# A change to a kernel

A Trainium2 kernel in raw Bass. Each change is traced through the code before it is run; then its result is given, and at the end why.

## The inputs

From the reference program:

~~~python
D_MODEL = 1024
BATCH = 1
SEQ = 256
DEPTH = 1
HEAD_DIM = 64
MIX_WIDTH = D_MODEL
RWKV_WIDTH = MIX_WIDTH // 2
MOBA_WIDTH = MIX_WIDTH - RWKV_WIDTH
RWKV_HEADS = RWKV_WIDTH // HEAD_DIM
MOBA_HEADS = MOBA_WIDTH // HEAD_DIM
DECAY_LORA = max(32, int(round(1.8 * D_MODEL ** 0.5 / 32)) * 32)
AAA_LORA = max(32, int(round(1.8 * D_MODEL ** 0.5 / 32)) * 32)
GATE_LORA = max(32, int(round(0.6 * D_MODEL ** 0.8 / 32)) * 32)
RWKV_LN_EPS = 64e-5
RWKV_PROJ = 3 * RWKV_WIDTH + DECAY_LORA + AAA_LORA + GATE_LORA
MOBA_PROJ = 3 * MOBA_WIDTH
IN_COLS = RWKV_PROJ + MOBA_PROJ
MOBA_BLOCK = 256
MOBA_TOPK = 3
MOBA_QUERY_CHUNK = 16
N_EXPERTS = 32
TOP_K = 4
D_FF = D_MODEL
SWIGLU_LIMIT = 7.0
SWIGLU_ALPHA = 1.702
EXPERT_ROWS = 128
NORM_EPS = 1e-6
N_MIXERS = 2
N_MEM = 256
MEM_HEADS = 4
MEM_HD = 64
SB_HEADS = 12
SB_HD = 64
SB_BLOCK = 128
HG_HEADS = 6
HG_DK = 128
HG_DV = 128
HG_CHUNK = 64
D_FF_2 = 4 * D_MODEL
D_MIX = SB_HEADS * SB_HD + MEM_HEADS * MEM_HD
LN_EPS = 1e-5
def setup_inputs(seed=0):
    out = dict(first_inputs(seed))
    for name, value in second_inputs(seed + 1).items():
        if name != "x":
            out[name + "_2"] = value
    return out
def setup_inputs(seed=0):
    import zlib
    import numpy as np
    out = dict(_drawn_inputs(seed))
    spreads = {}
    factors = {'norm1_g': 3.438,
     'rwkv_w_up': 8.0,
     'rwkv_k_k': 25.269,
     'rwkv_k_a': 3.539,
     'rwkv_ln_g': 18.589,
     'rwkv_ln_b': 45.591,
     'q_norm_g': 8.0,
     'k_norm_g': 8.0,
     'b_router': 30.878,
     'b_gate_up': 62.231,
     'b_down': 64.0,
     'ln_ffn_b_2': 2.782,
     'norm2_g': 4.894}
    for name, (base, spread) in spreads.items():
        noise = np.random.default_rng([zlib.crc32(name.encode()), seed]).standard_normal(out[name].shape)
        drawn = base * np.exp(spread * noise) if base else spread * noise
        out[name] = __import__('jax').numpy.asarray(drawn.astype(out[name].dtype))
    for name, factor in factors.items():
        out[name] = (out[name] * factor).astype(out[name].dtype)
    return out
~~~

## The kernel

This version passes the check below. Parts that the changes do not touch are left out, as marked.

~~~python
from contextlib import ExitStack
import math
import numpy as np
import concourse.bass as bass
from concourse import mybir
F32 = mybir.dt.float32
I32 = mybir.dt.int32
ALU = mybir.AluOpType
ACT = mybir.ActivationFunctionType
AX = mybir.AxisListType
P = 128
D = 1024
T = 256
KT = D // P
TT = T // P
HD = 64
RW = 512
RT = RW // P
# ... lines 19 to 27 left out
ALPHA = 2.0 ** 0.25
CAP = 64
RING = 8
PRO_RING = 4
# ... lines 32 to 39 left out
ROW = {}
_r = 0
for _name, _n in [("b_ada", 48), ("c", 8), ("norm1_g", 8), ("norm2_g", 8), ("mu", 15), ("w0", 4), ("a0", 4),
                  ("k_k", 4), ("k_a", 4), ("r_k", 4), ("ln_g", 4), ("ln_b", 4), ("qn", 1), ("kn", 1)]:
    ROW[_name] = _r
    _r += _n
N_ROWS = _r
ROW2 = {"lnm_g": N_ROWS, "lnm_b": N_ROWS + 8, "lnf_g": N_ROWS + 16, "lnf_b": N_ROWS + 24}
N_ROWS2 = 32
# ... lines 49 to 64 stand in the diff
}
class Chain:
    def __init__(self, eng, sem):
        self.eng, self.sem, self.n = eng, sem, 0
    def add(self, ins):
        self.n += 1
        ins.then_inc(self.sem, 1)
    def wait(self):
        self.eng.wait_ge(self.sem, self.n)
    def link(self, ins):
        self.add(ins)
        self.wait()
def build(nc, a, out):
    ctx = ExitStack()
    with ctx:
        def sb(name, shape, dt=F32):
            return ctx.enter_context(nc.sbuf_tensor(name, shape, dt))
        sems = {}
        def S(name):
            if name not in sems:
                sems[name] = ctx.enter_context(nc.semaphore(name))
            return sems[name]
        passed = {e: 0 for e in MILESTONES}
        def mark(name):
            e = next(e for e in MILESTONES if name in MILESTONES[e])
            assert MILESTONES[e][passed[e]] == name, (e, name)
            passed[e] += 1
            return S(f"{e}_milestones"), 1
        def at(name):
            e = next(e for e in MILESTONES if name in MILESTONES[e])
            return S(f"{e}_milestones"), MILESTONES[e].index(name) + 1
        ring = sb("ring", [P, RING, SLOT])
        ident = sb("ident", [P, P])
        ones = sb("ones", [P, P])
        blk = sb("blk", [P, P])
# ... lines 100 to 106 left out
        vmem = sb("vmem", [P, 2, T])
        sb_neg = sb("sb_neg", [P, 3 * P])
        mask_b = sb("mask_b", [P, 2 * P])
        mask_k = sb("mask_k", [P, 2 * P])
        lvl_c = sb("lvl_c", [P, 6, HD])
# ... lines 112 to 117 stand in the diff
        id4 = sb("id4", [P, E_N])
        mods = sb("mods", [P, 48])
        sc1 = sb("sc1", [P, KT])
        sc2 = sb("sc2", [P, KT])
        sigc = sb("sigc", [P, KT])
        rstd = sb("rstd", [P, T])
        small = sb("small", [P, 64])
# ... lines 125 to 145 left out
        yT = sb("yT", [P, KT, T])
        work = sb("work", [P, 6560])
        psum = ctx.enter_context(nc.psum_tensor("psum", [P, 8, 512], F32))
        def B(i):
            return psum[:, i, :]
        ws = ring[:, PRO_RING:RING, :].rearrange("p a b -> p (a b)")
        def view(base, off, shape):
            n = int(np.prod(shape))
            v = base[:, off:off + n]
            if len(shape) == 1:
                return v
            names = "abcd"[:len(shape)]
            kw = {names[i]: shape[i] for i in range(len(shape))}
            return v.rearrange(f"p ({' '.join(names)}) -> p {' '.join(names)}", **kw)
        hT_f = hT[:, :, :].rearrange("p a b -> p (a b)")
        tok_f = tok[:, :, :].rearrange("p a b -> p (a b)")
        work_f = work[:, :]
# ... lines 163 to 172 left out
        gT = view(ws, 11008, [RT, T])
        q_cum = view(ws, 12032, [RT, T])
        sg = view(ws, 13056, [RT, T])
        kk = view(ws, 14080, [RT, T])
        k2 = view(ws, 15104, [RT, T])
        praw = [view(work_f, 0, [4, T + 1]), view(work_f, 1028, [4, T + 1])]
        qk = view(work_f, 2056, [8, T])
        vm = view(work_f, 4104, [TT, RW])
        s0 = view(work_f, 5128, [RT, HD])
        bonus = view(work_f, 5384, [RT, T])
        lvl = view(ws, 3840, [len(LEVELS), P])
        lvl0n = view(ws, 4736, [P])
        bc16 = view(ws, 3840, [16, HD])
        sc_p = view(work_f, 0, [2, 3 * P])
        pt_p = view(work_f, 768, [2, 3 * P])
        ktr = [view(ws, 0, [8, 2 * P]), view(ws, 12032, [8, 2 * P])]
        atr = [view(ws, 2048, [8, P]), view(ws, 14080, [8, P])]
        y_inv = [view(ws, 3072, [8, HD]), view(work_f, 4096, [8, HD])]
        rr, uu = view(ws, 9984, [8, HD]), view(ws, 10496, [8, HD])
        diag = [view(work_f, 1024 * c, [8, HD]) for c in range(2)]
        off = [view(work_f, 1024 * c + 512, [8, HD]) for c in range(2)]
        bt = [view(work_f, 2048 + 512 * c, [8, HD]) for c in range(2)]
# ... lines 195 to 200 stand in the diff
        b_down = view(work_f, 0, [D])[0:E_N, :]
        silc_t = sb("silc_t", [P, KT, 32])
        silc = silc_t[:, :, :]
        ada_sb = [view(ws, 8192 + 512 * i, [512]) for i in range(2)]
        ada_late = [view(tok_f, 512 * i, [512]) for i in range(2)]
        act = view(work_f, 2048, [4, 2, CAP])
        act_tm = view(work_f, 2560, [512])
        xe = view(work_f, 3072, [4, 2, CAP])
        ended = yT[0:1, 2:8, :].rearrange("p a b -> p (a b)").rearrange("p (g e) -> p g e", g=N_ITEM)
        x_tm = yT[:, 0:2, :].rearrange("p a b -> p (a b)")
        ye = view(work_f, 3584, [512])
        sel = view(work_f, 4096, [TT, CAP])
        selw = view(work_f, 4224, [TT, 2, CAP])
        selT = view(work_f, 4480, [T])
        gt = view(work_f, 4736, [512])
        ut = view(work_f, 5248, [512])
        sgm = view(work_f, 5760, [512])
        one_e = view(work_f, 6272, [CAP])
        bgu = view(hT_f, 0, [512])
        mem_tok = view(ws, 9984, [TT, D])
# ... lines 221 to 235 left out
        def bank2(i):
            return B(i).rearrange("p (a b) -> p a b", a=2)
# ... lines 238 to 242 left out
        def pro_slot(n):
            return (n + 2) % PRO_RING
        def slot8(s, n=512):
            return ring[:, s, 0:KT * n].rearrange("p (k n) -> p k n", k=KT)
# ... lines 247 to 256 left out
        def _(sp_):
            def load(dst, src, sem):
                nc.sync.dma_start(dst, src).then_inc(sem, 16)
            for n in range(N_PRO):
                if n >= PRO_RING:
                    sp_.wait_ge(S("halves_used"), 2 * (n - PRO_RING + 1))
# ... lines 263 to 293 left out
            sp_.wait_ge(*at("y_ready"))
            for m in range(RING):
                if m >= PRO_RING:
                    sp_.wait_ge(S("halves_used"), 2 * (N_PRO - PRO_RING + (m - PRO_RING) + 1))
# ... lines 298 to 358 left out
        def _(g):
# ... lines 360 to 381 left out
            ch.wait()
# ... lines 383 to 407 left out
            ch.wait()
# ... lines 409 to 415 left out
            ch.wait()
# ... lines 417 to 440 left out
        def _(pe):
# ... lines 442 to 460 left out
            def arrived(n):
                pe.wait_ge(S(f"pro_in{pro_slot(n)}"), 16 * (sum(pro_slot(x) == pro_slot(n) for x in range(n + 1))))
            pe.wait_ge(*at("silc_ready"))
            for n in range(5):
                if n < 4:
# ... lines 466 to 469 left out
                    for k in range(KT):
                        q = 32 * (k % 4)
                        last = mm(B([0, 4][n % 2])[q:q + 32, :], silc[:, k, :], w[:, k, :], start=k < 4, stop=k >= 4)
                        if k % 4 == 3:
                            last.then_inc(S("halves_used"), 1)
                if n >= 1:
                    m = n - 1
                    pe.wait_ge(S("ada_copied"), m + 1)
                    if m >= 2:
                        pe.wait_ge(S("ada_summed"), m - 1)
# ... lines 480 to 488 left out
            def proj(n, job):
# ... lines 490 to 492 left out
                for half in range(2):
                    if job >= 4:
                        pe.wait_ge(S("proj_copied"), job - 3)
                    bank = 1 + job % 4
# ... lines 497 to 506 left out
                    last.then_inc(S("halves_used"), 1)
# ... lines 508 to 540 left out
            mm(B(0), blk[:, :], kki[:, 512:1024], start=True, stop=True).then_inc(*mark("kkss"))
            for n in (8, 9):
                if n == 8:
                    pe.wait_ge(*at("g_copied"))
# ... lines 545 to 564 left out
            pe.wait_ge(*at("rk_ready"))
            bon = bonus.rearrange("p m t -> p (m t)")
            mm(B(7), blk[:, :], bon[:, 0:512], start=True, stop=True)
            mm(B(0), blk[:, :], bon[:, 512:1024], start=True, stop=True).then_inc(*mark("bonss"))
# ... lines 569 to 572 left out
            vm_rows(0, range(4, KT)).then_inc(S("halves_used"), 1)
            pe.wait_ge(*at("qk_inv"))
            qk_spread(0, 5)
            qk_spread(2, 6)
            pe.wait_ge(*at("bonus_ready"))
# ... lines 578 to 583 left out
            vm_rows(1, range(4, KT)).then_inc(S("halves_used"), 1)
# ... lines 585 to 591 left out
            pe.wait_ge(*at("biki_ready"))
# ... lines 593 to 597 left out
            last.then_inc(*mark("biki_turned"))
            def mem_kv_part(i):
# ... lines 600 to 612 left out
                if i % 2:
                    last.then_inc(S("halves_used"), 1)
            def ada_product(x, bank):
                n = 8 + x if x < 10 else 10 + x
                arrived(n)
                for k in range(KT):
                    q = 32 * (k % 4)
                    last = mm(B(bank)[q:q + 32, :], silc[:, k, :], slot8(pro_slot(n))[:, k, :],
                              start=k < 4, stop=k >= 4)
                    if k % 4 == 3:
                        last.then_inc(S("halves_used"), 1)
            def ada_turn(x, bank):
                pe.wait_ge(S("ada_copied"), x + 1)
                for j in range(4):
                    last = tr(B(bank)[:, j * P:(j + 1) * P], ada_late[x % 2][:, j * P:(j + 1) * P])
                last.then_inc(S("ada_turned"), 1)
# ... lines 629 to 716 left out
            def wkv_out(c):
                o = B(4)
                for q, par_, m, p0 in heads:
                    h = 2 * m + par_
                    mm(o[p0:p0 + HD, m * P:(m + 1) * P], vtok[:, c, h * HD:(h + 1) * HD], ktr[c][:, q, P:2 * P],
                       start=m == 0, stop=False, skip_group_check=True)
                    if c:
                        mm(o[p0:p0 + HD, m * P:(m + 1) * P], s0[p0:p0 + HD, m, :], kr[p0:p0 + HD, m, 1, 1, :],
                           start=False, stop=False, skip_group_check=True)
                if c == 0:
                    for q, par_, m, p0 in heads:
# ... lines 728 to 733 stand in the diff
                else:
                    pe.wait_ge(S("s0_ready"), 1)
                for q, par_, m, p0 in heads:
                    h = 2 * m + par_
                    o = B(2 + par_)[:, m * HD:(m + 1) * HD]
                    last = mm(o, ktr[c][:, q, 0:P], vtok[:, c, h * HD:(h + 1) * HD], start=True, stop=c == 0)
                    if c:
                        last = mm(o, kr[p0:p0 + HD, m, 1, 0, :], s0[p0:p0 + HD, m, :], start=False, stop=True)
                last.then_inc(S("r_done"), 1)
# ... lines 743 to 751 stand in the diff
                    for a0 in (0, HD):
# ... lines 753 to 758 stand in the diff
                for q in range(8):
                    last = mm(B(1)[HD:P, q * HD:(q + 1) * HD], off[c][0:HD, q, :], uu[0:HD, q, :],
                              start=True, stop=True)
                last.then_inc(S("w_done"), 1)
# ... lines 763 to 768 left out
                if c == 0:
                    for q, par_, m, p0 in heads:
                        h = 2 * m + par_
                        last = mm(B(6)[p0:p0 + HD, m * HD:(m + 1) * HD], bitok[:, h * HD:(h + 1) * HD], uu[:, q, :],
                                  start=False, stop=m == RT - 1, skip_group_check=True)
                    last.then_inc(S("send_done"), 1)
                for q, par_, m, p0 in heads:
# ... lines 776 to 816 stand in the diff
            last.then_inc(*mark("x2ss"))
            ada_product(10, 3)
            ada_product(11, 2)
            ada_turn(10, 3)
            ada_turn(11, 2)
            pe.wait_ge(*at("h2_ready"))
# ... lines 823 to 828 left out
            last.then_inc(*mark("logits"))
            for b in range(4):
                for jj in range(2):
                    for i in range(TT):
                        k = 2 * b + jj
                        last = tr(B(4 + b)[:, (i * 2 + jj) * P:(i * 2 + jj + 1) * P], hT[:, k, i * P:(i + 1) * P])
                last.then_inc(S("h2_turned"), 1)
            pe.wait_ge(*at("sel_mask"))
            pe.wait_ge(S("ada_summed"), 12)
# ... lines 838 to 842 left out
            last.then_inc(*mark("ranks"))
# ... lines 844 to 846 left out
            last.then_inc(*mark("wt_turned"))
# ... lines 848 to 867 left out
            def scatter():
                for c in range(4):
                    for h in range(2):
                        m = 4 * h + c
                        last = mm(bank2(4 + m // 2)[:, m % 2, :], ye[CAP * h:CAP * (h + 1), c * P:(c + 1) * P],
                                  selT[CAP * h:CAP * (h + 1), :], start=False, stop=False,
                                  skip_group_check=True)
# ... lines 875 to 969 left out
            def sb_sums(i):
                pe.wait_ge(S("sb_sp"), i + 1)
                for par_ in range(2):
                    b = 2 + 2 * (i % 2) + par_
                    mm(B(b)[:, 0:3 * P], neg_tri[:, :], sp[i % 2][:, par_, 0:3 * P], start=False, stop=False,
                       skip_group_check=True)
                    last = mm(B(b)[:, P:T], neg_ones[:, :], sp[i % 2][:, par_, T:3 * P], start=False, stop=True,
                              skip_group_check=True)
# ... lines 978 to 1154 left out
        def _(ac):
# ... lines 1156 to 1190 left out
            for n, b in enumerate((4, 6)):
                ac.wait_ge(S("x_turned"), b - 3)
                A(xT[:, 2 * (b - 4):2 * (b - 4) + 2, :], bank2(b), ACT.Copy).then_inc(S("xcopy_a"), 1)
                A(hT[:, 2 * (b - 4):2 * (b - 4) + 2, :], bank2(b), ACT.Square).then_inc(S("xsq_a"), 1)
# ... lines 1195 to 1199 left out
            A(rstd[:, :], B(3)[:, 0:T], ACT.Sqrt, bias=small[:, 0:1], scale=1.0 / D).then_inc(S("rs_ready"), 1)
            for n in range(4):
                ac.wait_ge(S("halves_used"), 2 * n + 2)
                if n >= 2:
                    ac.wait_ge(S("ada_turned"), n - 1)
                A(ada_sb[n % 2], B([0, 4][n % 2]), ACT.Copy).then_inc(S("ada_copied"), 1)
# ... lines 1206 to 1211 left out
            def proj_copies(dsts):
                nonlocal job
                for dst in dsts:
                    ac.wait_ge(S("halves_used"), 2 * 4 + job + 1)
# ... lines 1216 to 1232 left out
            for m in range(RT):
                last = A(sg[:, m, :], bank2(5 + m // 2)[:, m % 2, :], ACT.Sigmoid,
                         bias=par[:, ROW["w0"] + m:ROW["w0"] + m + 1])
            last.then_inc(*mark("sg_ready"))
            ac.wait_ge(*at("lora_a"))
            for m in range(RT):
                last = A(aT[:, m, :], bank2([7, 0][m // 2])[:, m % 2, :], ACT.Sigmoid,
                         bias=par[:, ROW["a0"] + m:ROW["a0"] + m + 1])
# ... lines 1241 to 1245 left out
            A(kif, kk, ACT.Square).then_inc(*mark("kksq"))
# ... lines 1247 to 1249 left out
            last.then_inc(*mark("g_copied"))
# ... lines 1251 to 1254 left out
            for j in range(4):
                ac.wait_ge(S("halves_used"), 2 * 4 + job + 1)
                A(qk[:, 2 * j:2 * j + 2, :], bank2(1 + job % 4), ACT.Copy)
                A(yT[:, 2 * j:2 * j + 2, :], bank2(1 + job % 4), ACT.Square).then_inc(S("proj_copied"), 1)
                job += 1
            ac.wait_ge(*at("q_ready"))
            ac.wait_ge(*at("kk_ready"))
# ... lines 1262 to 1265 left out
            A(ki, q4, ACT.Exp, scale=EXP_HALF).then_inc(*mark("decays"))
            ac.wait_ge(*at("fac_arg"))
            A(fac[:, :], fac[:, :], ACT.Exp, scale=-EXP_HALF).then_inc(*mark("fac_ready"))
            ac.wait_ge(*at("qkss"))
            A(rstd[0:16, :], B(5)[0:16, 0:T], ACT.Sqrt, bias=small[0:16, 0:1], scale=1.0 / HD).then_inc(*mark("qk_rs"))
            nc.scalar.preload_act_table_set('natural_log_exp_and_others')
            ac.wait_ge(S("halves_used"), 2 * 10 + 1)
            A(vm[:, 0, :], B(1), ACT.Copy).then_inc(S("proj_copied"), 1)
            def rwkv_tokens():
                ac.wait_ge(S("halves_used"), 2 * 10 + 2)
                A(vm[:, 1, :], B(4), ACT.Copy).then_inc(S("proj_copied"), 1)
                ac.wait_ge(*at("vturned"))
                A(vtok[:, 0, :], B(5), ACT.Copy)
                A(vtok[:, 1, :], B(6), ACT.Copy).then_inc(*mark("vtok_ready"))
                ac.wait_ge(*at("biki_turned"))
                A(bitok, B(3), ACT.Copy, scale=-1.0)
                A(kitok, B(4), ACT.Copy).then_inc(*mark("biki_tok"))
            def ada_copy(x, bank):
                ac.wait_ge(S("halves_used"), 2 * (8 + x if x < 10 else 10 + x) + 2)
                if x >= 6:
                    ac.wait_ge(S("ada_turned"), x - 1)
                A(ada_late[x % 2], B(bank), ACT.Copy).then_inc(S("ada_copied"), 1)
            for i in range(RT):
# ... lines 1289 to 1299 left out
                A(pt_p[:, 0, :], B(3)[:, 0:3 * P], ACT.Copy)
                A(pt_p[:, 1, :], B(4)[:, 0:3 * P], ACT.Copy).then_inc(S("moba_tc"), 1)
                ac.wait_ge(S("moba_o"), i + 1)
                A(yT[:, 4 + i, :], B(5)[:, 0:T], ACT.Copy).then_inc(S("moba_oc"), 1)
                if i % 2:
                    ac.wait_ge(S("halves_used"), 2 * 11 + i // 2 + 1)
                    A((km, vmem)[i // 2][:, :, :], bank2(6), ACT.Copy).then_inc(S("mem_kv"), 1)
            def q8(v, n=8):
                return v.rearrange("p (q t) -> p q t", q=n)
            for c in range(TT):
                ac.wait_ge(S("kk_scores"), c + 1)
                for par_ in range(2):
                    last = A(diag[c][:, 4 * par_:4 * par_ + 4, :], q8(B([0, 6][c] + par_)[:, 0:T], 4), ACT.Copy)
                last.then_inc(S("kk_out"), 1)
                for par_ in range(2):
                    last = A(off[c][0:HD, 4 * par_:4 * par_ + 4, :], q8(B([0, 6][c] + par_)[0:HD, T:2 * T], 4), ACT.Copy)
                last.then_inc(S("kk_out"), 1)
            lv = [(4, 5, 6), (0, 1, 7)]
            for l in range(1, 6):
                for c in range(TT):
                    ac.wait_ge(S(f"bt_used{c}"), l)
# ... lines 1321 to 1352 stand in the diff
            ac.wait_ge(*at("x2ss"))
            A(rstd[:, :], B(0)[:, 0:T], ACT.Sqrt, bias=small[:, 0:1], scale=1.0 / D).then_inc(S("rs_ready"), 1)
            ada_copy(10, 3)
            ada_copy(11, 2)
            ac.wait_ge(S("xn_ready"), 2)
            for k in range(KT):
                last = A(hT[:, k, :], hT[:, k, :], ACT.Identity, bias=mods[:, 24 + k:25 + k], scale=sc2[:, k:k + 1])
            last.then_inc(*mark("h2_ready"))
# ... lines 1361 to 1363 left out
            for b in (0, 2):
                ac.wait_ge(S("h2_turned"), b + 1)
                A(tok[:, :, 2 * b * P:(2 * b + 2) * P], B(4 + b).rearrange("p (i x) -> p i x", i=2),
                  ACT.Copy).then_inc(S("h2tok_a"), 1)
            ac.wait_ge(*at("sel_mask"))
            for i in range(TT):
                last = A(prob[:, i, :], logit[:, i, :], ACT.Exp, bias=small[:, 40 + i:41 + i])
            last.then_inc(*mark("prob_e"))
            def x_out(g):
                ac.wait_ge(S("e_gather"), g)
                A(by_four(x_tm), B(0).rearrange("p (q c) -> p q c", c=4), ACT.Copy).then_inc(S("e_xtm"), 1)
            def xe_out(g):
                ac.wait_ge(S("e_xturn"), g)
                A(xe.rearrange("p c h s -> p (c h s)"), B(0), ACT.Copy).then_inc(S("e_xe"), 1)
# ... lines 1378 to 1383 left out
            with ac.Fori(0, total) as g:
                ac.wait_ge(S("e_gate"), g + 1)
                A(sgm, gt, ACT.Sigmoid, scale=1.702).then_inc(S("e_sig"), 1)
                x_out(g + 2)
                ac.wait_ge(S("e_actturn"), g + 1)
                A(act.rearrange("p c h s -> p (c h s)"), B(3), ACT.Copy).then_inc(S("e_actT"), 1)
                xe_out(g + 2)
                ac.wait_ge(S("e_down"), g * 2 + 2)
                A(ye, B(3), ACT.Copy).then_inc(S("e_ye"), 1)
# ... lines 1393 to 1398 left out
            def lin_a(j, dst, scale):
                ac.wait_ge(S("lin_done"), j + 1)
                A(dst, bank2(j % 2), ACT.Copy, scale=scale).then_inc(S("lin_a"), 1)
            def stay(i):
# ... lines 1403 to 1409 left out
                A(e, e, ACT.Ln, bias=1.0).then_inc(S("sb_ln"), 1)
            def weights(i):
                ac.wait_ge(S("sb_d"), i + 1)
                d = dd[i][:, :, 0:3 * P]
                A(d, d, ACT.Exp).then_inc(S("sb_w"), 1)
            def mem_exp(i):
                ac.wait_ge(S("mem_m"), i + 1)
                for r in range(4):
                    last = A(ms[:, r, :], B(6 + r // 2)[:, (r % 2) * T:(r % 2 + 1) * T], ACT.Exp,
                             bias=small[:, 16 + r:17 + r], accum_out=small[:, 20 + r:21 + r])
                last.then_inc(S("mem_e"), 1)
            def mem_turned_out(i):
                ac.wait_ge(S("mem_t"), i + 1)
                A(mpt.rearrange("p (a b) t -> p a (b t)", a=2), psum[:, 6:8, :], ACT.Copy).then_inc(S("mem_tc"), 1)
            def mem_values_out(i):
                ac.wait_ge(S("mem_o"), i + 1)
                A(yT[:, 6 + i, :], B(6)[:, 0:T], ACT.Copy).then_inc(S("mem_oc"), 1)
# ... lines 1427 to 1429 left out
            for b in range(2):
                ac.wait_ge(S("x3_turned"), b + 1)
                A(x3t[:, :, 2 * b * P:(2 * b + 2) * P], B(2 + b).rearrange("p (i x) -> p i x", i=2), ACT.Copy,
                  scale=ALPHA).then_inc(S("x3t_a"), 1)
# ... lines 1434 to 1453 left out
            for i in range(0, 6, 2):
                ac.wait_ge(S("sb_o"), i + 1)
                A(yT[:, i, :], B([0, 1, 6, 7, 2, 3][i])[:, 0:T], ACT.Copy).then_inc(S("sb_oc_a"), 1)
            def ln_root(n):
                ac.wait_ge(S("ln_stat"), n + 1)
                i = n % TT
                A(ln_r[:, i:i + 1], ln_mv[:, i, 1:2], ACT.Sqrt, bias=small[:, 2:3]).then_inc(S("ln_root"), 1)
            def x4_out(k, i):
                g0, b0 = ROW2["lnm_g"] + k, ROW2["lnm_b"] + k
                src = B(k // 4)[:, (k % 4) * P:(k % 4 + 1) * P] if i == 0 else B(2 + k // 2)[:, (k % 2) * P:(k % 2 + 1) * P]
                return A(xT[:, k, i * P:(i + 1) * P], src, ACT.Identity,
                         bias=par[:, b0:b0 + 1], scale=par[:, g0:g0 + 1])
# ... lines 1466 to 1474 left out
            for job in range(16):
# ... lines 1476 to 1478 left out
                A(fr[:, job % 2, :, :], bank2(job % 4), ACT.Relu).then_inc(S("up_relu"), 1)
# ... lines 1480 to 1482 left out
        def _(ve):
            ch = Chain(ve, S("dve_chain"))
            V = nc.vector
            def col(name, m, n=1):
                r = (ROW if name in ROW else ROW2)[name]
                return par[:, r + m:r + m + n]
# ... lines 1489 to 1491 left out
            V.memset(small[:, 3:64], 0.0).then_inc(*mark("eps_ready"))
            for n, b in enumerate((5, 7)):
                ve.wait_ge(S("x_turned"), b - 3)
                V.tensor_copy(xT[:, 2 * (b - 4):2 * (b - 4) + 2, :], bank2(b)).then_inc(S("xcopy_d"), 1)
# ... lines 1496 to 1507 left out
            def ada_sum(n, bank):
                ve.wait_ge(S("ada_turned"), n + 1)
                turned = B(bank).rearrange("p (j q r) -> p j q r", j=4, q=4)
                V.tensor_reduce(mods[:, 4 * n:4 * n + 4], turned[:, :, :, 0], AX.X, ALU.add).then_inc(S("ada_summed"), 1)
            for n in range(4):
                ada_sum(n, 5 + n % 2)
            ve.wait_ge(S("ada_summed"), 4)
# ... lines 1515 to 1522 left out
            for b in range(4):
                ve.wait_ge(S("mem_turned"), b + 1)
                V.tensor_copy(memT[:, 2 * b:2 * b + 2, :], bank2([7, 0, 2, 3][b])).then_inc(S("memT_ready"), 1)
            def mix_chunk(pr, dst, mu0, widths, copied):
# ... lines 1527 to 1536 left out
                ch.wait()
# ... lines 1538 to 1556 left out
            ch.wait()
# ... lines 1558 to 1560 left out
            V.tensor_tensor(sg, q_cum, sg, ALU.subtract).then_inc(*mark("q_ready"))
# ... lines 1562 to 1567 left out
            V.tensor_tensor(kk, kk, kif, ALU.mult).then_inc(*mark("kk_ready"))
# ... lines 1569 to 1572 left out
            ch.wait()
# ... lines 1574 to 1577 left out
            last.then_inc(*mark("rk_ready"))
            def c4(v):
                return v.rearrange("p m (c t) -> p m c t", c=TT)
            ve.wait_ge(*at("kk_ready"))
# ... lines 1582 to 1584 left out
            V.tensor_tensor(ki, ki, c4(k2), ALU.mult).then_inc(*mark("biki_ready"))
            ve.wait_ge(*at("qk_rs"))
            V.reciprocal(rstd[0:16, :], rstd[0:16, :]).then_inc(*mark("qk_inv"))
# ... lines 1588 to 1591 left out
            last.then_inc(*mark("bonus_ready"))
            V.tensor_tensor(kr[:, :, :, 0, :], kr[:, :, :, 0, :], c4(kk), ALU.mult)
            for n, (pair, bank) in enumerate([(0, 5), (2, 6), (1, 7), (3, 0)]):
                ve.wait_ge(S("qk_spread"), 2 * n + 2)
                V.scalar_tensor_tensor(out=qk[:, 2 * pair:2 * pair + 2, :], in0=bank2(bank),
                                       scalar=col("qn" if pair < 2 else "kn", 0), in1=qk[:, 2 * pair:2 * pair + 2, :],
                                       op0=ALU.mult, op1=ALU.mult).then_inc(S("qk_ready"), 1)
            V.tensor_tensor(kr[:, :, :, 1, :], kr[:, :, :, 1, :], c4(r_m), ALU.mult)
            for i in range(RT):
# ... lines 1601 to 1608 left out
                ch.wait()
                ch.add(V.tensor_reduce(small[:, 24:26], sc_p[:, :, 0:P], AX.X, ALU.max))
                ch.add(V.tensor_reduce(small[:, 26:28], sc_p[:, :, P:3 * P], AX.X, ALU.max))
                ch.wait()
                V.tensor_scalar(small[:, 16:20], small[:, 24:28], -ATT_SCALE, None, ALU.mult).then_inc(S("moba_m"), 1)
                ve.wait_ge(S("moba_e"), i + 1)
                ch.link(V.reciprocal(small[:, 28:32], small[:, 20:24]))
                V.tensor_tensor(sc_p[:, :, 0:P], sc_p[:, :, 0:P],
                                small[:, 28:30].unsqueeze(2).broadcast_to([P, 2, P]), ALU.mult)
# ... lines 1618 to 1623 stand in the diff
                return v.rearrange("p (q t) -> p q t", q=n)
            lv = [(4, 5, 6), (0, 1, 7)]
            for c in range(TT):
                x_bank = [4, 0][c]
                ve.wait_ge(S("kk_out"), 2 * c + 1)
                ch.add(V.tensor_tensor(xt_inv[c], diag[c], b8(lvl_c[:, 0, :]), ALU.mult))
                ve.wait_ge(S("x_scores"), c + 1)
                for j in range(2):
                    ch.add(V.tensor_tensor(x_inv[c][:, 4 * j:4 * j + 4, :], q8(B(x_bank + j)[:, 0:T], 4),
                                           lvl0n_c[:, :].unsqueeze(1).broadcast_to([P, 4, HD]), ALU.mult))
                ch.wait()
# ... lines 1635 to 1637 left out
                for j in range(2):
                    last = V.tensor_tensor(atr[c][:, 4 * j:4 * j + 4, :], q8(B(2 + j), 4),
                                           mask_b[:, P:2 * P].unsqueeze(1).broadcast_to([P, 4, P]), ALU.mult)
                last.then_inc(S("atr_ready"), 1)
            for l in range(1, 6):
                for c in range(TT):
                    ve.wait_ge(S(f"xtp{c}"), l)
                    if l < 5:
                        ve.wait_ge(S(f"xp{c}"), l)
                        V.tensor_tensor(x_inv[c], x_inv[c], q8(B(lv[c][2])), ALU.subtract).then_inc(S(f"x_ready{c}"), 1)
                    V.tensor_tensor(xt_inv[c], xt_inv[c], q8(B(lv[c][1])), ALU.subtract).then_inc(S(f"xt_ready{c}"), 1)
                    if l < 5 and c == 0:
                        ve.wait_ge(S("k_scores"), l)
                        kc, kh = (l - 1) // 2, (l - 1) % 2
                        for j in range(2):
                            q0 = 4 * j + 2 * kh
                            last = V.tensor_tensor(ktr[kc][:, q0:q0 + 2, :], q8(B(2 + j), 2),
                                                   mask_k[:, :].unsqueeze(1).broadcast_to([P, 2, T]), ALU.mult)
                        last.then_inc(S("ktr_ready"), 1)
# ... lines 1657 to 1663 stand in the diff
                if c == 0:
                    ve.wait_ge(S("send_done"), 1)
# ... lines 1666 to 1689 stand in the diff
                                           op0=ALU.add, op1=ALU.mult))
            for b in range(4):
                ve.wait_ge(S("halves_used"), 2 * 18 + b + 1)
                for jj in range(2):
                    k = 2 * b + jj
                    last = V.scalar_tensor_tensor(out=xT[:, k, :], in0=bank2(4 + b)[:, jj, :],
# ... lines 1696 to 1699 left out
            ch.link(V.reciprocal(rstd[:, :], rstd[:, :]))
            ve.wait_ge(*at("x2_ready"))
            V.tensor_tensor(hT[:, :, :], xT[:, :, :], rb, ALU.mult).then_inc(S("xn_ready"), 1)
            ada_sum(10, 3)
            ada_sum(11, 2)
            ve.wait_ge(S("ada_summed"), 12)
            ch.link(V.tensor_tensor(mods[:, 40:48], mods[:, 40:48], par[:, 40:48], ALU.add))
            ve.wait_ge(*at("logits"))
# ... lines 1708 to 1710 left out
            ch.wait()
# ... lines 1712 to 1715 left out
            ch.wait()
# ... lines 1717 to 1719 left out
            ch.wait()
# ... lines 1721 to 1723 left out
            ch.wait()
# ... lines 1725 to 1730 left out
            ve.wait_ge(*at("prob_e"))
# ... lines 1732 to 1737 left out
            ve.wait_ge(*at("ranks"))
# ... lines 1739 to 1744 left out
            ch.wait()
# ... lines 1746 to 1756 left out
            ve.wait_ge(*at("wt_turned"))
# ... lines 1758 to 1811 left out
            def lin_d(j, dst, scale=1.0):
                ve.wait_ge(S("lin_done"), j + 1)
                src = B(j % 2) if len(dst.shape) == 2 else bank2(j % 2)
                V.tensor_scalar(dst, src, scale, None, ALU.mult).then_inc(S("lin_d"), 1)
# ... lines 1816 to 1832 left out
            def mem_max(i):
# ... lines 1834 to 1836 left out
                V.tensor_scalar(small[:, 16:20], small[:, 24:28], -1.0, None, ALU.mult).then_inc(S("mem_m"), 1)
# ... lines 1838 to 1868 left out
            for i in range(1, 6, 2):
                ve.wait_ge(S("sb_o"), i + 1)
                V.tensor_copy(yT[:, i, :], B([0, 1, 6, 7, 2, 3][i])[:, 0:T]).then_inc(S("sb_oc_d"), 1)
            def half(v, h):
# ... lines 1873 to 1886 left out
            for i in range(TT):
# ... lines 1888 to 1891 left out
                for h in range(2):
                    V.tensor_scalar(half(tok[:, i, :], h), half(tok[:, i, :], h), ln_mv[:, i, 0:1], ln_r[:, i:i + 1],
                                    ALU.subtract, ALU.mult).then_inc(S("ln_xn"), 1)
            for k in (2, 3, 6, 7):
                ve.wait_ge(S("ln_turned"), 2 + k // 2)
                V.tensor_scalar(xT[:, k, P:T], B(2 + k // 2)[:, (k % 2) * P:(k % 2 + 1) * P], col("lnm_g", k),
                                col("lnm_b", k), ALU.mult, ALU.add).then_inc(S("x4_d"), 1)
# ... lines 1899 to 1903 left out
            ch.wait()
# ... lines 1905 to 1911 left out
            ch.wait()
# ... lines 1913 to 1940 left out
~~~

## The check

Each version is built for the chip and then run in the instruction-level simulator with its race detector on. The run must end, and the outputs must be finite and agree with the reference within bounds. A version can fail by a data race, a semaphore race, a deadlock, NaN or inf, wrong values, a read of memory that it has not written, or a refusal by the build. The simulator fills memory that was never written with NaN and refuses most reads of bytes that still belong to an earlier tile.

## Change 1, to the kernel above

~~~diff
--- before.py
+++ after.py
@@ -49,16 +49,16 @@
 MILESTONES = {
     "tensor": [
         "par_turned", "xss", "lora_w", "lora_a", "lora_g", "kkss", "bonss", "qkss", "vturned",
-        "biki_turned", "gn_mean", "gn_var", "x2ss", "logits", "ranks", "wt_turned",
+        "biki_turned", "x2ss", "logits", "ranks", "wt_turned",
     ],
     "scalar": [
         "sigc_ready", "h_ready", "tanh_ready", "gate_sig", "sg_ready", "a_ready", "kksq",
         "g_copied", "kk_norm", "decays", "fac_ready", "qk_rs", "vtok_ready", "biki_tok",
-        "gn_meanc", "gn_sq", "gn_rs", "x2sq", "h2_ready", "prob_e",
+        "x2sq", "h2_ready", "prob_e",
     ],
     "vector": [
         "eps_ready", "xsq_d", "silc_ready", "mods_ready", "kk_raw", "q_ready", "fac_arg",
-        "kk_ready", "rk_ready", "biki_ready", "qk_inv", "bonus_ready", "gn_cent", "y_ready",
+        "kk_ready", "rk_ready", "biki_ready", "qk_inv", "bonus_ready", "cen_ready", "y_ready",
         "x2_ready", "sel_mask", "wt_ready", "npass_ready", "zeroed",
         "wtT_ready",
     ],
@@ -112,6 +112,7 @@
         lvl0n_c = sb("lvl0n_c", [P, HD])
         id_c = sb("id_c", [P, HD])
         strip = sb("strip", [P, 30])
+        cen = sb("cen", [P, P])
         par = sb("par", [P, N_ROWS + N_ROWS2])
         b_rout = sb("b_rout", [1, E_N])
         w_rout = sb("w_rout", [P, KT, E_N])
@@ -195,6 +196,8 @@
         x_inv = [view(work_f, 3072, [8, HD]), view(ws, 15104, [8, HD])]
         xt_inv = [view(work_f, 3584, [8, HD]), view(ws, 15616, [8, HD])]
         w2 = view(work_f, 4608, [8, HD])
+        gn_sq = [view(ws, 6912 + 1024 * c, [RT, P]) for c in range(2)]
+        gn_y = [view(ws, 7424 + 1024 * c, [RT, P]) for c in range(2)]
         prow = view(ws, 0, [P])
         prow2 = view(ws, 128, [P])
         wl = view(work_f, 2056, [3, RW])
@@ -728,6 +731,18 @@
                         h = 2 * m + par_
                         mm(B(6)[p0:p0 + HD, m * HD:(m + 1) * HD], kitok[:, h * HD:(h + 1) * HD],
                            vtok[:, 0, h * HD:(h + 1) * HD], start=m == 0, stop=False, skip_group_check=True)
+            def group_centre(c, bank):
+                pe.wait_ge(S("yo_copied"), c + 1)
+                if c == 0:
+                    pe.wait_ge(*at("cen_ready"))
+                mm(B(bank), cen[:, :], yT[:, 0:RT, c * P:(c + 1) * P], start=True, stop=True)\
+                    .then_inc(S("gn_centred"), 1)
+            def group_spread(c, bank):
+                pe.wait_ge(S("gn_squared"), c + 1)
+                if c == 0:
+                    pe.wait_ge(S("gn_scaled"), 1)
+                mm(B(bank), blk[:, :], gn_sq[c].rearrange("p m t -> p (m t)"), start=True, stop=True)\
+                    .then_inc(S("gn_spread"), 1)
             for c in range(TT):
                 if c == 0:
                     pe.wait_ge(S("ktr_ready"), 4)
@@ -743,9 +758,10 @@
                 if c == 0:
                     for c_ in range(TT):
                         pe.wait_ge(S(f"xt_ready{c_}"), 6)
+                else:
+                    group_centre(0, 6)
+                    pe.wait_ge(S("ada_summed"), 5)
                 ada_product(4 + c, 7)
-                if c:
-                    pe.wait_ge(S("yo_copied"), 1)
                 pe.wait_ge(S("rr_a"), c + 1)
                 pe.wait_ge(S("rr_d"), c + 1)
                 for q in range(8):
@@ -753,6 +769,8 @@
                         last = mm(B(0)[a0:a0 + HD, q * HD:(q + 1) * HD], xt_inv[c][a0:a0 + HD, q, :],
                                   rr[a0:a0 + HD, q, :], start=True, stop=True)
                 last.then_inc(S("w_done"), 1)
+                if c:
+                    group_spread(0, 6)
                 wkv_out(c)
                 ada_turn(4 + c, 7)
                 pe.wait_ge(S("w_copied"), 2 * c + 1)
@@ -776,41 +794,35 @@
                     last = mm(B(4)[p0:p0 + HD, m * P:(m + 1) * P], uu[:, q, :], atr[c][:, q, :],
                               start=False, stop=m == RT - 1, skip_group_check=True)
                 last.then_inc(S("yo_done"), 1)
-            yrf = yT[:, 0:RT, :].rearrange("p m t -> p (m t)")
-            pe.wait_ge(S("yo_copied"), 2)
-            for j in range(2):
-                last = mm(B(j), blk[:, :], yrf[:, 512 * j:512 * (j + 1)], start=True, stop=True)
-            last.then_inc(*mark("gn_mean"))
+            def w_out_part(n, half, ks):
+                for jj in range(2):
+                    j = 2 * half + jj
+                    for k in ks:
+                        last = mm(bank2(4 + 2 * (n - 18) + half)[:, jj, :], slot8(pro_slot(n))[:, k, j * P:(j + 1) * P],
+                                  yT[:, k, :], start=k == 4 and jj == 0, stop=k == 3, skip_group_check=True)
+                return last
+            group_centre(1, 0)
             pe.wait_ge(S("ada_summed"), 6)
             ada_product(6, 7)
-            ada_product(7, 6)
-            pe.wait_ge(*at("gn_sq"))
-            gsq = work_f[:, 0:1024]
-            for j in range(2):
-                last = mm(B(2 + j), blk[:, :], gsq[:, 512 * j:512 * (j + 1)], start=True, stop=True)
-            last.then_inc(*mark("gn_var"))
+            group_spread(1, 5)
+            ada_product(7, 2)
             ada_turn(6, 7)
-            ada_turn(7, 6)
-            pe.wait_ge(S("ada_summed"), 7)
-            ada_product(8, 7)
-            pe.wait_ge(S("ada_summed"), 8)
-            ada_product(9, 6)
-            ada_turn(8, 7)
-            ada_turn(9, 6)
+            ada_turn(7, 2)
+            ada_product(8, 1)
+            ada_product(9, 3)
+            ada_turn(8, 1)
+            ada_turn(9, 3)
+            arrived(18)
+            w_out_part(18, 0, range(4, KT))
             pe.wait_ge(*at("y_ready"))
-            for n in (18, 19):
-                arrived(n)
-                if n == 19:
+            w_out_part(18, 0, range(4)).then_inc(S("halves_used"), 1)
+            for half in range(1, 4):
+                n = 18 + half // 2
+                if half == 2:
+                    arrived(19)
                     pe.wait_ge(S("ada_summed"), 10)
-                w = slot8(pro_slot(n))
-                for half in range(2):
-                    b = 4 + 2 * (n - 18) + half
-                    for jj in range(2):
-                        j = 2 * half + jj
-                        for k in range(KT):
-                            last = mm(bank2(b)[:, jj, :], w[:, k, j * P:(j + 1) * P], yT[:, k, :],
-                                      start=k == 0, stop=k == KT - 1)
-                    last.then_inc(S("halves_used"), 1)
+                w_out_part(n, half % 2, range(4, KT))
+                w_out_part(n, half % 2, range(4)).then_inc(S("halves_used"), 1)
             pe.wait_ge(*at("x2sq"))
             for k in range(KT):
                 last = mm(B(0)[:, 0:T], ones[:, :], hT[:, k, :], start=k == 0, stop=k == KT - 1)
@@ -1321,32 +1333,33 @@
                     if l > 1:
                         ac.wait_ge(S(f"xp{c}"), l - 1)
                     A(y_inv[c], q8(B(lv[c][0])), ACT.Copy).then_inc(S(f"y_copied{c}"), 1)
+            def group_square(c, bank):
+                ac.wait_ge(S("gn_centred"), c + 1)
+                A(gn_sq[c], q8(B(bank), RT), ACT.Square).then_inc(S("gn_squared"), 1)
+            def group_root(c, bank):
+                ac.wait_ge(S("gn_spread"), c + 1)
+                ch.link(A(gn_sq[c], q8(B(bank), RT), ACT.Ln, bias=small[:, 1:2], scale=1.0 / HD))
+                A(gn_sq[c], gn_sq[c], ACT.Exp, scale=-0.5).then_inc(S("gn_root"), 1)
             for c in range(TT):
                 ac.wait_ge(S("r_done"), c + 1)
                 A(rr[:, 0:4, :], q8(B(2)[:, 0:T], 4), ACT.Copy).then_inc(S("rr_a"), 1)
+                if c:
+                    group_square(0, 6)
                 ada_copy(4 + c, 7)
                 ac.wait_ge(S("w_done"), 3 * c + 1)
                 A(uu, q8(B(0)), ACT.Copy).then_inc(S("w_copied"), 1)
+                if c:
+                    group_root(0, 6)
                 ac.wait_ge(S("w_done"), 3 * c + 2)
                 A(w2[HD:P, :, :], q8(B(1)[HD:P, :]), ACT.Copy).then_inc(S("w_copied"), 1)
                 ac.wait_ge(S("yo_done"), c + 1)
                 A(yT[:, 0:RT, c * P:(c + 1) * P], q8(B(4), RT), ACT.Copy).then_inc(S("yo_copied"), 1)
-            gsq = view(work_f, 0, [RT, T])
-            gmean = view(work_f, 1024, [RT, T])
-            ac.wait_ge(*at("gn_mean"))
-            for j in range(2):
-                last = A(gmean[:, 2 * j:2 * j + 2, :], bank2(j), ACT.Copy, scale=1.0 / HD)
-            last.then_inc(*mark("gn_meanc"))
-            ac.wait_ge(*at("gn_cent"))
-            A(gsq, yT[:, 0:RT, :], ACT.Square).then_inc(*mark("gn_sq"))
+            group_square(1, 0)
             ada_copy(6, 7)
-            ada_copy(7, 6)
-            ac.wait_ge(*at("gn_var"))
-            for j in range(2):
-                last = A(gmean[:, 2 * j:2 * j + 2, :], bank2(2 + j), ACT.Sqrt, bias=small[:, 1:2], scale=1.0 / HD)
-            last.then_inc(*mark("gn_rs"))
-            ada_copy(8, 7)
-            ada_copy(9, 6)
+            group_root(1, 5)
+            ada_copy(7, 2)
+            ada_copy(8, 1)
+            ada_copy(9, 3)
             ac.wait_ge(*at("x2_ready"))
             dma(b_down, a["b_down"][0], S("b_down_in"))
             A(hT[:, :, :], xT[:, :, :], ACT.Square).then_inc(*mark("x2sq"))
@@ -1618,6 +1631,15 @@
                 V.tensor_tensor(sc_p[:, :, P:3 * P], sc_p[:, :, P:3 * P],
                                 small[:, 30:32].unsqueeze(2).broadcast_to([P, 2, T]), ALU.mult)\
                     .then_inc(S("moba_p"), 1)
+            def group_scale(c, bank):
+                ve.wait_ge(S("gn_squared"), c + 1)
+                V.tensor_tensor(gn_y[c], q8(B(bank), RT), gT[:, :, c * P:(c + 1) * P], ALU.mult)\
+                    .then_inc(S("gn_scaled"), 1)
+            def group_out(c):
+                ve.wait_ge(S("gn_root"), c + 1)
+                ve.wait_ge(S("gn_scaled"), c + 1)
+                ch.link(V.tensor_tensor(gn_y[c], gn_y[c], gn_sq[c], ALU.mult))
+                return V.tensor_tensor(yT[:, 0:RT, c * P:(c + 1) * P], gn_y[c], bonus[:, :, c * P:(c + 1) * P], ALU.add)
             def b8(v):
                 return v.unsqueeze(1).broadcast_to([P, 8, HD])
             def q8(v, n=8):
@@ -1657,7 +1679,20 @@
             for c in range(TT):
                 ve.wait_ge(S("r_done"), c + 1)
                 V.tensor_copy(rr[:, 4:8, :], q8(B(3)[:, 0:T], 4)).then_inc(S("rr_d"), 1)
+                if c:
+                    group_scale(0, 6)
                 ada_sum(4 + c, 7)
+                if c == 0:
+                    ve.wait_ge(*at("g_copied"))
+                    ve.wait_ge(*at("bonus_ready"))
+                    for m in range(RT):
+                        ch.add(V.scalar_tensor_tensor(out=bonus[:, m, :], in0=bonus[:, m, :], scalar=col("ln_b", m),
+                                                      in1=gT[:, m, :], op0=ALU.add, op1=ALU.mult))
+                    ch.wait()
+                    for m in range(RT):
+                        ch.add(V.tensor_scalar(gT[:, m, :], gT[:, m, :], col("ln_g", m), None, ALU.mult))
+                    V.scalar_tensor_tensor(out=cen[:, :], in0=blk[:, :], scalar=-1.0 / HD, in1=ident[:, :],
+                                           op0=ALU.mult, op1=ALU.add).then_inc(*mark("cen_ready"))
                 ve.wait_ge(S("w_done"), 3 * c + 3)
                 V.tensor_tensor(uu[HD:P, :, :], uu[HD:P, :, :], q8(B(5)[HD:P, :]), ALU.subtract)\
                     .then_inc(S("u_ready"), 1)
@@ -1666,24 +1701,13 @@
                     ve.wait_ge(*at("fac_ready"))
                     V.tensor_tensor(s0[:, :, :], q8(B(6)[:, 0:T], RT), fac[:, :].unsqueeze(2).broadcast_to([P, RT, HD]),
                                     ALU.mult).then_inc(S("s0_ready"), 1)
-            yr = yT[:, 0:RT, :]
-            gmean = view(work_f, 1024, [RT, T])
-            ve.wait_ge(*at("gn_meanc"))
-            V.tensor_tensor(yr, yr, gmean, ALU.subtract).then_inc(*mark("gn_cent"))
+            ch.add(group_out(0))
+            group_scale(1, 0)
             ada_sum(6, 7)
-            ada_sum(7, 6)
-            ve.wait_ge(*at("gn_rs"))
-            ch.link(V.reciprocal(gmean, gmean))
-            ve.wait_ge(*at("gn_cent"))
-            ch.link(V.tensor_tensor(yr, yr, gmean, ALU.mult))
-            for m in range(RT):
-                ch.add(V.tensor_scalar(yT[:, m, :], yT[:, m, :], col("ln_g", m), col("ln_b", m), ALU.mult, ALU.add))
-            ch.wait()
-            ch.link(V.tensor_tensor(yr, yr, bonus, ALU.add))
-            V.tensor_tensor(yr, yr, gT, ALU.mult).then_inc(*mark("y_ready"))
-            ve.wait_ge(*at("y_ready"))
-            ada_sum(8, 7)
-            ada_sum(9, 6)
+            group_out(1).then_inc(*mark("y_ready"))
+            ada_sum(7, 2)
+            ada_sum(8, 1)
+            ada_sum(9, 3)
             ve.wait_ge(S("ada_summed"), 10)
             ch.link(V.tensor_tensor(mods[:, 16:40], mods[:, 16:40], par[:, 16:40], ALU.add))
             ch.link(V.scalar_tensor_tensor(out=sc2[:, :], in0=mods[:, 32:40], scalar=1.0, in1=col("norm2_g", 0, 8),
~~~

### Trace

1. Hunks in order.
 - `MILESTONES`: the `gn_*` names go and `cen_ready` joins vector.
 - `cen` is a new SBUF tensor [128,128], 512 bytes per partition.
 - Views `gn_sq[c]` (ws 6912, 7936) and `gn_y[c]` (ws 7424, 8448) are new, 512 floats each.
 - PE: `group_centre` and `group_spread` are new, on banks 6, 0 and 5. The `yo_copied` wait moves and an `ada_summed` 5 wait is added.
 - PE tail: late ada products go to banks 7, 2, 1, 3, and `w_out_part` splits k on banks 4 to 7.
 - ACT: `group_square` and `group_root` use Ln and Exp; the old mean and Sqrt code goes.
 - DVE: `group_scale`, `group_out`, the fold of ln_b and ln_g into `bonus` and `gT`, and `cen`; the old tail goes.

2. Milestones. The tensor list now goes `biki_turned`, `x2ss`, and the removed marks `gn_mean` and `gn_var` go with their waits. Scalar goes `biki_tok`, `x2sq`. Vector emits `bonus_ready`, then `cen_ready` at c == 0, then `y_ready`, in list order. The assertion in `mark` holds.

3. Algebra. `cen` = ident - blk/64, which is symmetric, so `cen.T @ yT` is y minus its head mean. `gn_sq` is squared and summed by `blk`. `Ln(sum/64 + eps)` then `Exp(-0.5 *)` gives 1/sqrt(var + eps). `bonus` becomes (bonus + ln_b)·gT with the old gT, because `ch.wait()` stands before `gT` is multiplied by ln_g. The result is centred·gT·ln_g·rstd + (bonus + ln_b)·gT, the old expression rearranged.

4. Is the scaled `gT` complete when `group_scale(0, 6)` reads it? The `ch.add` increments are not waited on directly. `group_scale` waits `gn_squared` 1, from ACT after `gn_centred` 1, from PE after `cen_ready`. That is on a DVE instruction issued behind the `gT` ones. The Trainium skill's PSUM page gives the VectorE queue as strict FIFO, while its VectorE page warns that the pipeline drain alone does not secure a read. Here a semaphore path from the later instruction stands between, so this closes.

5. Bank 6, trip c = 1. PE first passes `pe.wait_ge(S("s0_ready"), 1)`, the DVE read of bank 6. `group_centre(0, 6)` waits `yo_copied` 1 and writes. ACT squares; DVE's `group_scale` waits `gn_squared` 1, so the two readers are serial. The PSUM page makes even two readers of one bank and quadrant a collision, and this wait removes it. `group_spread(0, 6)` waits `gn_squared` 1 and `gn_scaled` 1, so both reads are done before the overwrite. ACT's root read is ordered before `w_out_part(19, 0)` on bank 6 through `gn_root`, `group_out` and `y_ready`.

6. Moved wait: `yo_copied` 1 protected bank 4 before `wkv_out(1)`. It now sits inside `group_centre(0, 6)`, earlier in PE order, so it still protects it. Bank 7 for `ada_product(5, 7)` gets `ada_summed` 5.

7. Can trip c = 1 lock? PE: r matmuls, centre (needs yo 1 and cen), product 5, waits rr, w_done 4, spread (needs square and scale), `wkv_out`, turn 5 (needs `ada_copied` 6), `w_copied` 3. ACT: rr, square, `ada_copy(5)`, uu, root (needs `gn_spread` 1, issued before `wkv_out`), then w2. DVE: rr_d, scale, `ada_sum(5)`. `cen_ready` comes after `ada_sum(4, 7)`, which needs turn 4 in trip 0. Every producer precedes its waiter; no cycle.

8. Tail. `group_centre(1, 0)` waits `yo_copied` 2; ACT's uu read of bank 0 is earlier in ACT order. `ada_product(6, 7)` waits `ada_summed` 6. `group_spread(1, 5)`: the earlier bank 5 reader is the DVE `u_ready` subtraction; the PE wait for it is probably among omitted lines, but the yo products use the resulting `uu`. Square and scale of chunk 1 read bank 0, serial by `gn_squared` 2. Products 7, 8, 9 use banks 2, 1, 3: the readers were rr by ACT (`rr_a` 2), w2 (`w_copied`) and rr by DVE (`rr_d` 2), all before `yo_copied` 2.

9. ada counts. Products 6 to 9 bring `halves_used` to 30, 32, 34, 36, matching `2 * (8 + x) + 2`. `ada_copy(8, 1)` waits `ada_turned` 7, meaning turn 6, which PE issues before product 8; `ada_copy(9, 3)` waits 8, turn 7. `ada_late[x % 2]` is free each time. `ada_sum` is called 6, 7, 8, 9 on 7, 2, 1, 3, the turn order. ACT's `group_root(1, 5)` sits after `ada_copy(6, 7)`, and PE issues product 6 before the spread. No cycle.

10. `w_out_part`. Start is set only at k == 4 with jj == 0; by the PSUM page it clears the written bits of the whole bank. The jj = 1 half then overwrites at k = 4 and adds from k = 5, and k = 0..3 add later. Columns are disjoint, so the idiom is legal. Increments give 37, 38, 39, 40 for banks 4, 5, 6, 7, matching `2 * 18 + b + 1`. Bank 4 was last read by the copy of `yo_copied` 2. Bank 5 waits `y_ready`. Banks 6 and 7 also wait `ada_summed` 10.

11. The first part reads `yT[:, 4:8, :]` before `y_ready`. ACT wrote those rows at `moba_oc`, ahead of the `yo_copied` 2 copy in its FIFO, and PE has waited for 2. Weights: `arrived(18)` precedes it; that load needs 2·15 = 30 halves, already met at product 6.

12. `y_ready` frees ws for SP's refill. `group_out(0)` is only `ch.add`ed, but the `ch.link` in `group_out(1)` waits the full chain count, which includes it. `gn_scaled` 2 covers the `gT` read and `gn_root` 2 covers ACT and the PE spread. `yT` chunk 0 is therefore complete at `y_ready`.

13. ws 6912 to 8960: which earlier contents live there? Printed views leave 4864 to 9984 uncovered, and the deciding lines 163 to 172 are omitted. The sizes of `kr` (2048), the bi/ki pair (2048) and the `bitok`/`kitok` pair (1024) fill exactly 5120 floats, and the new region equals one 2048 block. If that block is bi/ki, its scores are consumed before `ktr_ready` 4 and the level waits. No printed overlap contradicts this. `ada_sb` at 8192 is long finished.

14. In-place `gn_sq`: PE reads it before `gn_spread`, ACT overwrites after, with `ch.link` between Ln and Exp. `ch` in the scalar block is not printed (lines 1156 to 1190 omitted). The 3-D moving operand `yT[:, 0:RT, ...]` has 4·128 = 512 columns against a [P,512] output; counts agree. DVE operands: at most one PSUM input each, fp32, legal. `cen` adds 512 bytes; no total can be formed. `b_down` into work 0 waits `x2_ready`, and the old `gsq` use there is gone.

15. Nothing printed fails. The riskiest new access is the pair of readers and the overwrite of bank 6 in trip 1, closed by `ve.wait_ge(S("gn_squared"), c + 1)` and `pe.wait_ge(S("gn_scaled"), 1)`. Residual doubt lies in the omitted ws views, the scalar `ch` and the unseen `mm` helper. Forecast: the version passes.

Verdict before the run: it passes the check (chance of passing: 82 in 100).

### Result

The version passed the check. It also gave the right result on a Trainium2 chip.

## Why change 1 passed

A near version failed with a data race:

~~~text
PsumBankConflict: PSUM bank conflict (core 0): Activation READ(psum) and the earlier DVE READ(psum) both use PSUM bank 6, partitions 0-31, and nothing orders them: the earlier instruction is DVE instruction #170 and engine Activation is only synchronized with DVE instructions through #168.
Prior Instruction I-4470 : DVE TensorTensor wait:S[gn_centred]>=1 out=[dt.float32@ring_set+23808:[[32768, 128], [1, 512]]] in=[dt.float32@psum_set+3072:[[4096, 128], [1, 512]], dt.float32@ring_set+27392:[[32768, 128], [256, 4], [1, 128]]] op=AluOpType.mult  update:S[gn_scaled]++1
[cut]
~~~

From that version to this one:

~~~diff
--- before.py
+++ after.py
@@ -740,5 +740,6 @@
             def group_spread(c, bank):
                 pe.wait_ge(S("gn_squared"), c + 1)
-                pe.wait_ge(S("gn_scaled"), c + 1)
+                if c == 0:
+                    pe.wait_ge(S("gn_scaled"), 1)
                 mm(B(bank), blk[:, :], gn_sq[c].rearrange("p m t -> p (m t)"), start=True, stop=True)\
                     .then_inc(S("gn_spread"), 1)
@@ -804,5 +805,5 @@
             pe.wait_ge(S("ada_summed"), 6)
             ada_product(6, 7)
-            group_spread(1, 0)
+            group_spread(1, 5)
             ada_product(7, 2)
             ada_turn(6, 7)
@@ -1356,5 +1357,5 @@
             group_square(1, 0)
             ada_copy(6, 7)
-            group_root(1, 0)
+            group_root(1, 5)
             ada_copy(7, 2)
             ada_copy(8, 1)
@@ -1632,5 +1633,5 @@
                     .then_inc(S("moba_p"), 1)
             def group_scale(c, bank):
-                ve.wait_ge(S("gn_centred"), c + 1)
+                ve.wait_ge(S("gn_squared"), c + 1)
                 V.tensor_tensor(gn_y[c], q8(B(bank), RT), gT[:, :, c * P:(c + 1) * P], ALU.mult)\
                     .then_inc(S("gn_scaled"), 1)
~~~

The most exposed place is bank 6 in trip c = 1. `group_centre(0, 6)` fills it, then ACT's `group_square(0, 6)` and DVE's `group_scale(0, 6)` both read it. In this version `ve.wait_ge(S("gn_squared"), c + 1)` holds DVE's read until ACT's Square has finished.

The near version had `ve.wait_ge(S("gn_centred"), c + 1)`, so both readers started from the same PE increment. Its message shows this. The prior DVE TensorTensor waits `S[gn_centred]>=1` and reads `psum_set+3072`, which is 6·512, bank 6. Its second input at 27392 is 16384 + 11008, `gT`. Its output at 23808 is 16384 + 7424, `gn_y[0]`. The cut message does not print the ACT instruction; it is likely the Square, because the near version's root read waits `gn_spread`, behind PE's wait on `gn_scaled`.

The rule comes from the message and the PSUM page of the Trainium skill: two engines on one bank and quadrant must be ordered, reads included.

PE's overwrite of bank 6 still waits `gn_squared` 1 and `gn_scaled` 1. For chunk 1 the `gn_scaled` wait is gone, and the spread goes to bank 5, so DVE's read of bank 0 is not overwritten.

The trace in hindsight. The forecast was right, and for the real cause. Step 5 decided it: it names the reader pair on bank 6, the rule that reads collide, and the wait that serialises them. Step 8 applies the same wait to bank 0.

Step 13 is false in "Printed views leave 4864 to 9984 uncovered": `ada_sb`, `view(ws, 8192 + 512 * i, [512])` for i = 0 and 1, covers 8192 to 9216. The same step later names that view and retires it.

Step 13 also guessed the left-out views in that region, step 8 guessed an omitted PE wait for bank 5, and step 14 left the scalar block's `ch` open. The pass settles that the checker found no fault at any of these; it does not print the lines.

To carry over. When two engines are made to read one fresh PSUM bank, check that one reader waits on the other's completion and not only on the matmul that filled the bank; when a wait before the overwrite is dropped, check that the overwrite has moved to another bank or that another wait still protects it.
